# A change to a kernel

A Trainium2 kernel in Tile for eight cores. Each change is traced through the code before it is run; then its result is given, and at the end why.

## The inputs

From the reference program:

~~~python
D_MODEL = 1024
BATCH = 1
SEQ = 256
DEPTH = 2
CONV_WIDTH = 512
CONV_A_K = 3
N_HEADS = 8
HEAD_DIM = 64
ATTN_WIDTH = N_HEADS * HEAD_DIM
ROT_DIM = HEAD_DIM // 4
ROPE_THETA = 500000.0
MOBA_BLOCK = 256
MOBA_TOPK = 3
Q_CHUNK = 64
LRU_WIDTH = 512
LRU_BLOCKS = 8
LRU_BLOCK_DIM = LRU_WIDTH // LRU_BLOCKS
CONV_C_K = 4
LRU_C = 8.0
N_BRANCHES = 3
IN_COLS = 3 * CONV_WIDTH + 3 * ATTN_WIDTH + 2 * LRU_WIDTH + N_BRANCHES * D_MODEL
D_FF = 2816
N_EXPERTS = 8
TOP_K = 2
EXPERT_FF = 3584
EPS = 1e-6
NEG = -1e30
kernel_name = "hybrid_gated_conv_moba_rglru_moe"
_drawn_inputs = setup_float32
def setup_float32(seed: int = 0) -> dict:
    key = jax.random.key(0)
    ks = iter(jax.random.split(key, 32))
    L = DEPTH
    n_dense = (DEPTH + 1) // 2
    n_moe = DEPTH // 2
    def nrm(shape, fan_in):
        return jax.random.normal(next(ks), shape, jnp.float32) * (fan_in ** -0.5)
    def gain(shape):
        return 1.0 + 0.02 * jax.random.normal(next(ks), shape, jnp.float32)
    def bias(shape):
        return 0.02 * jax.random.normal(next(ks), shape, jnp.float32)
    a0 = jax.random.uniform(next(ks), (L, LRU_WIDTH), jnp.float32, 0.9, 0.999)
    return {
        "x": jax.random.normal(next(ks), (BATCH, SEQ, D_MODEL), jnp.float32),
        "norm_mix": gain((L, D_MODEL)),
        "w_in": nrm((L, D_MODEL, IN_COLS), D_MODEL),
        "conv_a_w": nrm((L, CONV_A_K, CONV_WIDTH), CONV_A_K),
        "wo_a": nrm((L, CONV_WIDTH, D_MODEL), CONV_WIDTH),
        "q_norm": gain((L, HEAD_DIM)),
        "k_norm": gain((L, HEAD_DIM)),
        "wo_b": nrm((L, ATTN_WIDTH, D_MODEL), ATTN_WIDTH),
        "conv_c_w": nrm((L, CONV_C_K, LRU_WIDTH), CONV_C_K),
        "conv_c_b": bias((L, LRU_WIDTH)),
        "rg_w_r": nrm((L, LRU_BLOCKS, LRU_BLOCK_DIM, LRU_BLOCK_DIM), LRU_BLOCK_DIM),
        "rg_b_r": bias((L, LRU_WIDTH)),
        "rg_w_i": nrm((L, LRU_BLOCKS, LRU_BLOCK_DIM, LRU_BLOCK_DIM), LRU_BLOCK_DIM),
        "rg_b_i": bias((L, LRU_WIDTH)),
        "rg_lambda": jnp.log(a0 / (1.0 - a0)),
        "wo_c": nrm((L, LRU_WIDTH, D_MODEL), LRU_WIDTH),
        "w_o": nrm((L, D_MODEL, D_MODEL), D_MODEL),
        "norm_ffn": gain((L, D_MODEL)),
        "ffn_w_gate": nrm((n_dense, D_MODEL, D_FF), D_MODEL),
        "ffn_w_up": nrm((n_dense, D_MODEL, D_FF), D_MODEL),
        "ffn_w_down": nrm((n_dense, D_FF, D_MODEL), D_FF),
        "moe_router": nrm((n_moe, D_MODEL, N_EXPERTS), D_MODEL),
        "moe_w_gate": nrm((n_moe, N_EXPERTS, D_MODEL, EXPERT_FF), D_MODEL),
        "moe_w_up": nrm((n_moe, N_EXPERTS, D_MODEL, EXPERT_FF), D_MODEL),
        "moe_w_down": nrm((n_moe, N_EXPERTS, EXPERT_FF, D_MODEL), EXPERT_FF),
    }
def setup_float32(seed=0):
    import zlib
    import numpy as np
    out = dict(_drawn_inputs(seed))
    spreads = {}
    factors = {'q_norm': 4.356, 'k_norm': 6.474, 'rg_b_r': 8.0, 'rg_b_i': 6.767}
    for name, (base, spread) in spreads.items():
        noise = np.random.default_rng([zlib.crc32(name.encode()), seed]).standard_normal(out[name].shape)
        drawn = base * np.exp(spread * noise) if base else spread * noise
        out[name] = __import__('jax').numpy.asarray(drawn.astype(out[name].dtype))
    for name, factor in factors.items():
        out[name] = (out[name] * factor).astype(out[name].dtype)
    return out
def setup_inputs():
    return {k: jnp.asarray(v).astype(jnp.bfloat16) for k, v in setup_float32(0).items()}
~~~

## The kernel

This version passes the check below.

~~~python
from contextlib import ExitStack
import numpy as np
import concourse.bass as bass
from concourse import mybir
from concourse.masks import make_identity, make_causal_mask
BF = mybir.dt.bfloat16
F16 = mybir.dt.float16
F32 = mybir.dt.float32
A = mybir.AluOpType
ACT = mybir.ActivationFunctionType
AX = mybir.AxisListType
C8 = ("core_a", "core_b", "hbm")
GROUPS = [list(range(8))]
def input_shard_spec():
    return {
        "conv_a_w": (None, None, C8),
        "conv_c_w": (None, None, C8),
        "conv_c_b": (None, C8),
        "rg_w_r": (None, C8, None, None),
        "rg_w_i": (None, C8, None, None),
        "rg_b_r": (None, C8),
        "rg_b_i": (None, C8),
        "rg_lambda": (None, C8),
        "wo_a": (None, None, C8),
        "wo_b": (None, None, C8),
        "wo_c": (None, None, C8),
        "w_o": (None, C8, None),
        "ffn_w_gate": (None, None, C8),
        "ffn_w_up": (None, None, C8),
        "ffn_w_down": (None, C8, None),
        "moe_w_gate": (None, C8, None, None),
        "moe_w_up": (None, C8, None, None),
        "moe_w_down": (None, C8, None, None),
    }
def rope_tables():
    inv = 500000.0 ** (-np.arange(0, 16, 2, dtype=np.float64) / 16)
    ang = (np.arange(256)[:, None] * inv[None, :]).T
    c, s = np.cos(ang), np.sin(ang)
    return np.stack([np.concatenate([c, c]), np.concatenate([s, -s])], axis=1).astype(np.float32)
def perm_blocks():
    t = np.zeros((128, 128), np.float16)
    for o in (0, 64):
        for j in range(8):
            t[o + 8 + j, o + j] = 1.0
            t[o + j, o + 8 + j] = 1.0
    return t
def kernel(tc, ins, outs):
    with ExitStack() as es:
        es.enter_context(tc.manual_schedule(engines={mybir.EngineType.SP}))
        _body(tc, ins, outs, es)
def _body(tc, ins, outs, es):
    nc = tc.nc
    V, S, G, T = nc.vector, nc.scalar, nc.gpsimd, nc.tensor
    const = es.enter_context(tc.sbuf_pool(name="const", bufs=1))
    sb = es.enter_context(tc.sbuf_pool(name="sb", bufs=1))
    sb2 = es.enter_context(tc.sbuf_pool(name="sb2", bufs=2))
    big = es.enter_context(tc.sbuf_pool(name="big", bufs=1))
    ps = es.enter_context(tc.psum_pool(name="ps", bufs=8))
    MO, WO, XO, XEND = 0, 81920, 114688, 143360
    YO, YEND = XEND, XEND + 30720
    xcur = [XO]
    def xt(shape, dt, name):
        n = 1
        for v in shape[1:]:
            n *= v
        n *= 4 if dt == F32 else 2
        n = (n + 31) // 32 * 32
        o = xcur[0]
        assert o + n <= XEND, (name, o + n)
        xcur[0] = o + n
        return big.tile(shape, dt, name=name, offset=o)
    def yt(shape, dt, name, off):
        n = 1
        for v in shape[1:]:
            n *= v
        n *= 4 if dt == F32 else 2
        assert YO + off + n <= YEND, name
        return big.tile(shape, dt, name=name, offset=YO + off)
    stream = []
    DEEP = 2.0
    def wdma(out, in_, us):
        i = nc.sync.dma_start(out=out, in_=in_)
        acc = 0.0
        for prev, pus in reversed(stream):
            if acc >= DEEP:
                tc.add_manual_dep(i.ins, prev.ins.name,
                                  mybir.DependencyInfo(mybir.DependencyClass.Sync, mybir.DependencyReason.DATA),
                                  reason="stream depth")
                break
            acc += pus
        if gate_on:
            tc.add_manual_dep(i.ins, gate_on.pop().ins.name,
                              mybir.DependencyInfo(mybir.DependencyClass.Sync, mybir.DependencyReason.DATA),
                              reason="exchange first")
        stream.append((i, us))
        return i
    gate_on = []
    todo = []
    def hold(i):
        gate_on[:] = [i]
    def pump(us):
        done = 0.0
        while todo and done + todo[0][2] <= us + 0.01:
            p = todo.pop(0)
            wdma(*p[:3])
            done += p[2]
        return us - done
    def need(label):
        while any(p[3] == label for p in todo):
            wdma(*todo.pop(0)[:3])
    def pump_all():
        pump(1e9)
    def put(out, in_, us, label=None):
        todo.append((out, in_, us, label))
    def bank(name, dt=F32, n=512, p=128):
        return ps.tile([128, 512 if dt == F32 else 1024], dt, name=name, tag="b")
    H = slice(64, 128)
    order = tc.manual_schedule(engines={mybir.EngineType.DVE, mybir.EngineType.Activation})
    order.__enter__()
    lamr = const.tile([128, 2], BF, name="lamr")
    parm = const.tile([16, 128], BF, name="parm")
    qkg = const.tile([128, 2], BF, name="qkg")
    with nc.allow_non_contiguous_dma(reason="parameter columns"):
        nc.sync.dma_start(out=lamr[H, :], in_=ins["rg_lambda"].rearrange("l c -> c l"))
    x = ins["x"][0]
    x_tok = [xt([128, 1024], BF, "x_tok%d" % i) for i in range(2)]
    for i in range(2):
        wdma(x_tok[i][:], x[128 * i:128 * i + 128, :], 0.8)
    lam = const.tile([128, 4, 2], F32, name="lam")
    pid = nc.sync.partition_id()
    w_in = ins["w_in"]
    wi, wo, wo2 = {}, {}, {}
    def load_win(l):
        wi[l] = [big.tile([128, 8, 2, 64], BF, name="wi%d" % j, offset=WO + 2048 * j) for j in range(7)]
        main = w_in[l, :, 0:4096].rearrange("(k p) (s r c) -> p k s r c", p=128, s=8, r=8)
        for j, s in enumerate((3, 4, 2, 6, 0, 7, 1, 5)):
            put(wi[l][j // 2][:, :, j % 2, :], main[:, :, s, bass.ds(pid, 1), :].rearrange("p k r c -> p k (r c)"), 0.73, "mix")
        gat = w_in[l, :, 4096:7168].rearrange("(k p) (b r c) -> p k b r c", p=128, b=3, r=8)
        for b in range(3):
            put(wi[l][4 + b][:].rearrange("p k a c -> p k (a c)"),
                 gat[:, :, b, bass.ds(pid, 1), :].rearrange("p k r c -> p k (r c)"), 1.46, "mix")
    def load_wo(l):
        wo[l] = sb.tile([128, 3, 4, 128], BF, name="wo")
        for b, n in ((0, "wo_a"), (2, "wo_c"), (1, "wo_b")):
            put(wo[l][:, b], ins[n][l].rearrange("(q j) n -> q j n", j=4), 0.4, "mix")
        wo2[l] = sb.tile([128, 1024], BF, name="wo2")
        put(wo2[l][:], ins["w_o"][l], 0.8, "mix")
    load_win(0)
    pump(3.0)
    x_own = sb.tile([32, 1024], BF, name="x_own")
    nc.sync.dma_start(out=x_own[:], in_=x[bass.ds(pid * 32, 32), :])
    load_wo(0)
    pump_all()
    zeros = const.tile([128, 512], BF, name="zeros")
    V.memset(zeros[:], 0.0)
    def warm(n):
        wb = bank("wb")
        for _ in range(n):
            T.matmul(wb[:], zeros[:, 0:128], zeros[:], start=True, stop=True)
    identb = const.tile([128, 128], BF, name="identb")
    make_identity(nc, identb[:])
    identh = const.tile([128, 128], F16, name="identh")
    identf = const.tile([128, 128], F32, name="identf")
    par = const.tile([48, 128], BF, name="par")
    V.memset(par[:], 0.0)
    rt = nc.inline_tensor(rope_tables(), name="rope_tab")
    rope = const.tile([128, 2, 256], F32, name="rope")
    rgs = [const.tile([128, 2, 256], F32, name="rg%d" % l) for l in range(2)]
    V.memset(rope[:, 0, :], 1.0)
    V.memset(rope[:, 1, :], 0.0)
    with nc.allow_non_contiguous_dma(reason="parameter columns"):
        G.dma_start(out=parm[:], in_=ins["norm_mix"].rearrange("l (k p) -> (l k) p", p=128))
        G.dma_start(out=qkg[0:64, :], in_=ins["q_norm"].rearrange("l c -> c l"))
        G.dma_start(out=qkg[64:128, :], in_=ins["k_norm"].rearrange("l c -> c l"))
    for o in (0, 64):
        G.dma_start(out=rope[o:o + 16, :, :], in_=rt[:])
    G.dma_start(out=par[0:8, 64:128], in_=ins["conv_c_w"].rearrange("l k c -> (l k) c"))
    for l in range(2):
        G.dma_start(out=par[4 * l + 1:4 * l + 4, 0:64], in_=ins["conv_a_w"][l])
    for j, n in enumerate(("conv_c_b", "rg_b_r", "rg_b_i")):
        G.dma_start(out=par[8 + 2 * j:10 + 2 * j, 64:128], in_=ins[n][:, :])
    G.dma_start(out=par[32:48, :], in_=ins["norm_ffn"].rearrange("l (k p) -> (l k) p", p=128))
    pbt = nc.inline_tensor(perm_blocks(), name="perm_blk")
    perm = const.tile([128, 128], F16, name="perm")
    G.dma_start(out=perm[:], in_=pbt[:])
    rgw = const.tile([128, 2, 2, 64], BF, name="rgw")
    for j, n in enumerate(("rg_w_r", "rg_w_i")):
        G.dma_start(out=rgw[64:128, :, j, :], in_=ins[n][:, 0].rearrange("l i c -> i l c"))
    router = const.tile([128, 8, 8], BF, name="router")
    G.dma_start(out=router[:], in_=ins["moe_router"][0].rearrange("(k p) e -> p k e", p=128))
    mask = const.tile([128, 128], BF, name="mask")
    make_causal_mask(nc, mask[:], -1e30)
    ones = const.tile([128, 128], BF, name="ones")
    V.memset(ones[:], 1.0)
    onesf = const.tile([128, 128], F32, name="onesf")
    V.memset(onesf[:], 1.0)
    blk2 = const.tile([128, 2], F32, name="blk2")
    V.memset(blk2[:], 0.0)
    V.memset(blk2[0:64, 0:1], 1.0)
    V.memset(blk2[64:128, 1:2], 1.0)
    tri = const.tile([128, 128], BF, name="tri")
    G.memset(tri[:], 1.0)
    G.affine_select(out=tri[:], in_=tri[:], compare_op=A.is_ge, fill=0.0, base=0, pattern=[[1, 128]], channel_multiplier=-1)
    iot = const.tile([128, 256], F16, name="iot")
    G.iota(iot[:], pattern=[[1, 256]], base=1, channel_multiplier=0, allow_small_or_imprecise_dtypes=True)
    g32 = const.tile([128, 4, 8], F32, name="g32")
    kc = const.tile([128, 3], F32, name="kc")
    for j, v in enumerate((1024 * 1e-6, 64 * 1e-6, 1.0)):
        V.memset(kc[:, j:j + 1], v)
    def rsqrt(out, tmp, in_, j):
        S.activation(tmp, in_, ACT.Sqrt, bias=kc[:, j:j + 1])
        V.reciprocal(out, tmp)
    cur = {}
    def open_block(bufs):
        st = ExitStack()
        cur["cc"] = st.enter_context(tc.collective(replica_groups=GROUPS, shared_outs=[b[:] for b in bufs], sems=len(bufs)))
        cur["st"] = st
        cur["slots"] = list(cur["cc"].sems)
    def close_block():
        cur["st"].close()
    def exchange(dst, src, **kw):
        cc, recv = cur["cc"], cur["slots"].pop(0)
        inc = cc.remote_dma_broadcast_einops(dst, src, remote_sem=recv, **kw)
        cc.wait_inc(recv, inc, acquire=[dst])
    cpos = const.tile([128, 2], F32, name="cpos")
    cneg = const.tile([128, 2], F32, name="cneg")
    qkgain = const.tile([128, 2], F32, name="qkgain")
    warm(14)
    acts = [yt([128, 4, 256], F16, "act%d" % b, 2048 * b) for b in range(3)]
    rcv8 = [yt([128, 8, 256], F16, "rcv8_%d" % i, 14336 + 4096 * i) for i in range(2)]
    hT2 = sb.tile([128, 8, 8, 32], F16, name="hT2")
    hT1 = sb.tile([128, 8, 8, 32], F16, name="hT1")
    open_block(acts + [rcv8[0], hT2, rcv8[1], hT1])
    V.tensor_copy(lam[H, 0, :], lamr[H, :])
    S.activation(lam[H, 1], lam[H, 0], ACT.Abs)
    S.activation(lam[H, 2], lam[H, 1], ACT.Exp, scale=-1.0)
    V.tensor_scalar(lam[H, 2], lam[H, 2], 1.0, None, A.add)
    S.activation(lam[H, 3], lam[H, 2], ACT.Ln)
    V.tensor_copy(identh[:], identb[:])
    ss = sb.tile([128, 2], F32, name="ss")
    rs = sb.tile([128, 2], F32, name="rs")
    junk = xt([128, 1024], F32, "junk")
    hn = [xt([128, 1024], F16, "hn%d" % i) for i in range(2)]
    hT = big.tile([128, 8, 8, 32], F16, name="hT0", offset=MO + 77824)
    for i in range(2):
        V.scalar_tensor_tensor(junk[:], x_tok[i][:], 1.0, x_tok[i][:], A.mult, A.mult, accum_out=ss[:, i:i + 1])
    dmy = sb.tile([128, 1], F32, name="dmy")
    S.activation(dmy[H], lam[H, 3, 0:1], ACT.Sqrt, scale=0.0)
    V.tensor_scalar(lam[H, 1], lam[H, 0], -1.0, 0.0, A.mult, A.max)
    V.tensor_tensor(lam[H, 3], lam[H, 3], lam[H, 1], A.add)
    V.tensor_scalar(cpos[H], lam[H, 3], 4.0, None, A.mult)
    V.tensor_scalar(cneg[H], lam[H, 3], -4.0, None, A.mult)
    pm = bank("pm", BF)
    T.transpose(pm[:, 0:16], parm[:], identb[0:16, 0:16])
    V.tensor_scalar(g32[:, 0:2, :].rearrange("p a b -> p (a b)"), pm[:, 0:16], 32.0, None, A.mult)
    warm(4)
    rsqrt(rs[:], ss[:], ss[:], 0)
    for i in range(2):
        V.tensor_scalar(hn[i][:], x_tok[i][:], rs[:, i:i + 1], None, A.mult)
    V.tensor_scalar(qkgain[:], qkg[:], 8.0, None, A.mult)
    for i in range(2):
        tb = [bank("tb", F16) for _ in range(2)]
        for k in range(8):
            T.transpose(tb[k % 2][:, 128 * (k // 2):128 * (k // 2) + 128], hn[i][:, 128 * k:128 * k + 128], identh[:])
        for k in range(8):
            dst = hT[:, 4 * i:4 * i + 4, k, :]
            src = tb[k % 2][:, 128 * (k // 2):128 * (k // 2) + 128].rearrange("p (r t) -> p r t", r=4)
            if k % 2 == 0:
                V.tensor_scalar(dst, src, g32[:, 0, k:k + 1], None, A.mult)
            else:
                S.activation(dst, src, ACT.Copy, scale=g32[:, 0, k:k + 1])
    for j in range(2):
        V.tensor_scalar(rgs[0][:, j, :], rope[:, j, :], qkgain[:, 0:1], None, A.mult)
    warm(4)
    V.tensor_copy(identf[:], identb[:])
    parT = const.tile([128, 48], F32, name="parT")
    hb = const.tile([128, 4], F32, name="hb")
    diag = const.tile([128, 2, 4, 128], BF, name="diag")
    xT = const.tile([128, 8, 32], F32, name="xT")
    def load_params():
        pp = bank("pp", BF)
        T.transpose(pp[:, 0:48], par[:], identb[0:48, 0:48])
        V.tensor_copy(parT[:], pp[:, 0:48])
        for k in range(4):
            if k < 2:
                V.tensor_scalar(diag[:, 0, k, :], identb[:], parT[:, k:k + 1], None, A.mult)
            else:
                S.activation(diag[:, 0, k, :], identb[:], ACT.Copy, scale=parT[:, k:k + 1])
    def load_late():
        for k in range(4):
            G.tensor_scalar(diag[:, 1, k, :], identb[:], parT[:, 4 + k:5 + k], None, A.mult)
        V.tensor_scalar(g32[:, 2:4, :].rearrange("p a b -> p (a b)"), parT[:, 32:48], 32.0, None, A.mult)
        xb = bank("xb", BF)
        for k in range(8):
            T.transpose(xb[:, 32 * k:32 * k + 32], x_own[:, 128 * k:128 * k + 128], identb[0:32, 0:32])
        V.tensor_copy(xT[:].rearrange("p a b -> p (a b)"), xb[:, 0:256])
    order.__exit__(None, None, None)
    def norm_T(rp, gi, seg=None, dt=F16):
        rp3 = rp[:, 0:256].rearrange("p (a b) -> p a b", a=8)
        sq = sb.tile([128, 8, 32], BF, name="sq")
        S.activation(sq[:].rearrange("p a b -> p (a b)"), rp[:, 0:256], ACT.Square)
        xg = sb.tile([128, 8, 32], F32, name="xg")
        V.tensor_tensor(xg[:], rp3, g32[:, gi, :].unsqueeze(2).broadcast_to([128, 8, 32]), A.mult)
        V.tensor_copy(xT[:].rearrange("p a b -> p (a b)"), rp[:, 0:256])
        sp = bank("sp")
        for k in range(8):
            T.matmul(sp[:, 0:32], ones[:], sq[:, k, :], start=(k == 0), stop=(k == 7))
        warm(13 if gi < 3 else 4)
        rr = sb.tile([128, 32], F32, name="rr")
        rsqrt(rr[:], rr[:], sp[:, 0:32], 0)
        h = sb.tile([128, 8, 32], dt, name="h_own")
        i = V.tensor_tensor(h[:], xg[:], rr[:].unsqueeze(1).broadcast_to([128, 8, 32]), A.mult)
        if seg is not None:
            hold(i)
            pump(seg)
        return h
    def gather_h(h, hT):
        exchange(hT[:].rearrange("p a b c -> p a (b c)"), h[:].rearrange("p b c -> p (b c)"), repeat="R p f -> S p R f")
        return hT
    def send_partials(pb, rcv, c0=0, nb=4, seg=0.0):
        n = 2 * nb
        snd = yt([128, 8, n, 32], F16, "snd%d" % n, 8704 if n == 8 else 14336)
        for i in range(nb):
            dst = snd[:, :, 2 * i:2 * i + 2, :]
            src = pb[i][:].rearrange("p (c s t) -> p s c t", c=2, s=8)
            if i % 2 == 0:
                last = V.tensor_copy(dst, src)
            else:
                S.copy(dst, src)
        rp = bank("rp")
        T.matmul(rp[:, 0:32 * n], identf[:], xT[:, c0:c0 + n, :].rearrange("p a b -> p (a b)"), start=True, stop=False)
        if nb == 4:
            hold(last)
            pump(seg)
            warm(11)
        exchange(rcv[:], snd[:].rearrange("p s c t -> p s (c t)"), rearrange="R p S f -> S p R f")
        return rcv, rp
    def add_partials(rcv, rp, c0=0, nb=4):
        n = 2 * nb
        for r in range(8):
            T.matmul(rp[:, 0:32 * n], identh[:], rcv[:, r, :], start=False, stop=(r == 7))
        return rp
    def mixer(l, hT, seg):
        w = wi[l]
        left = pump(seg[0])
        xcur[0] = XO
        def proj(out, j, k0=0, k1=8):
            for k in range(k0, k1):
                T.matmul(out, w[j][:, k].rearrange("p a c -> p (a c)"), hT[:, :, k, :], start=(k == 0), stop=(k == 7))
        P2 = lambda n, dt=F32: xt([128, 256], dt, n)
        rg = rgs[l]
        U = xt([128, 260], F16, "U")
        G.memset(U[:, 0:3], 0.0)
        gate = xt([128, 3, 256], F16, "gate")
        order = tc.manual_schedule(engines={mybir.EngineType.PE, mybir.EngineType.DVE, mybir.EngineType.Activation})
        order.__enter__()
        b0, b1 = bank("b0"), bank("b1")
        proj(b0[:, 0:256], 0)
        aq, c1, s1 = P2("aq"), P2("c1", F16), P2("s1", F16)
        S.activation(aq[:], b0[:, 0:256], ACT.Square)
        V.tensor_tensor(c1[:], b0[:, 0:256], rg[:, 0, :], A.mult)
        V.tensor_tensor(s1[:], b0[:, 0:256], rg[:, 1, :], A.mult)
        proj(b1[:, 0:256], 1, 0, 5)
        sq4 = bank("sq4")
        for i in range(2):
            T.matmul(sq4[:, 2 * i:2 * i + 2], aq[:, 128 * i:128 * i + 128], blk2[:], start=True, stop=True)
        proj(b1[:, 0:256], 1, 5, 8)
        if l == 0:
            load_params()
        rs4 = xt([128, 2, 2], F32, "rs4")
        S.activation(rs4[:].rearrange("p a b -> p (a b)"), sq4[:, 0:4], ACT.Sqrt, bias=kc[:, 1:2])
        V.reciprocal(rs4[:], rs4[:])
        S.copy(U[64:128, 3:259], b1[64:128, 0:256])
        dmy = sb.tile([128, 1], F32, name="dmy")
        S.activation(dmy[:], rs4[:, 0, 0:1], ACT.Tanh, scale=0.0)
        dg = xt([128, 2, 128], F32, "dg")
        for i in range(2):
            V.tensor_scalar(dg[:, i, :], identf[:], rs4[:, i, 1:2], None, A.mult)
        rsq = xt([128, 2], F32, "rsq")
        V.tensor_scalar(rsq[:], rs4[:, :, 0], 0.125, None, A.mult)
        rot = bank("rot")
        T.matmul(rot[:, 0:256], identh[:], c1[:], start=True, stop=False)
        T.matmul(rot[:, 0:256], perm[:], s1[:], start=False, stop=True)
        cvp = bank("cvp")
        for j in range(4):
            T.matmul(cvp[H, 0:256], diag[H, l, j, 64:128], U[H, j:j + 256], start=(j == 0), stop=(j == 3))
        kb = bank("kb")
        T.matmul(kb[:, 0:256], onesf[:], dg[:].rearrange("p a b -> p (a b)"), start=True, stop=True)
        xch = P2("xch", F16)
        V.tensor_scalar(xch[H], cvp[H, 0:256], parT[H, 8 + l:9 + l], None, A.add)
        qk = xt([64, 2, 256], F16, "qk")
        kr = xt([64, 256], F32, "kr")
        V.tensor_copy(kr[:], rot[64:128, 0:256])
        ri = bank("ri")
        T.matmul(ri[H, 0:256], rgw[H, l, 0, :], xch[H], start=True, stop=True)
        T.matmul(ri[H, 256:512], rgw[H, l, 1, :], xch[H], start=True, stop=True)
        b2 = bank("b2")
        proj(b2[:, 0:256], 2)
        if l == 0:
            V.tensor_scalar(hb[H], parT[H, 10:14], 0.5, None, A.mult)
        tr, ti, aa, th = P2("tr"), P2("ti"), P2("aa"), P2("th")
        S.activation(tr[H], ri[H, 0:256], ACT.Tanh, scale=0.5, bias=hb[H, l:l + 1])
        S.activation(aa[H], tr[H], ACT.Exp, scale=cneg[H, l:l + 1], bias=cneg[H, l:l + 1])
        S.activation(th[H], tr[H], ACT.Tanh, scale=cpos[H, l:l + 1], bias=cpos[H, l:l + 1])
        S.activation(ti[H], ri[H, 256:512], ACT.Tanh, scale=0.5, bias=hb[H, 2 + l:3 + l])
        V.tensor_tensor(qk[:, 1, :], kr[:], kb[0:64, 0:256], A.mult)
        V.tensor_copy(qk[:, 0, :], rot[0:64, 0:256])
        sc = bank("sc")
        scs = [sc[:, 0:128], sc[:, 128:384]]
        T.matmul(scs[0], qk[:, 0, 0:128], qk[:, 1, 0:128], start=True, stop=False)
        T.matmul(scs[0], identb[:], mask[:], start=False, stop=True)
        T.matmul(scs[1][:, 0:128], qk[:, 0, 128:256], qk[:, 1, 0:128], start=True, stop=True)
        T.matmul(scs[1][:, 128:256], qk[:, 0, 128:256], qk[:, 1, 128:256], start=True, stop=False)
        T.matmul(scs[1][:, 128:256], identb[:], mask[:], start=False, stop=True)
        xg_ = P2("xg_")
        V.tensor_copy(xg_[:], b2[:, 0:256])
        gi_, gt = P2("gi"), P2("gt")
        G.tensor_tensor(gt[H], xg_[H], xg_[H], A.mult)
        G.tensor_scalar(gt[H], gt[H], 0.044715, 1.0, A.mult, A.add)
        G.tensor_tensor(gi_[H], gt[H], xg_[H], A.mult)
        mx = xt([128, 2], F32, "mx")
        pe = xt([128, 384], F16, "pe")
        ph = xt([128, 384], F16, "ph")
        sm = xt([128, 2], F32, "sm")
        rng = [(0, 128), (128, 384)]
        for i in range(2):
            V.tensor_reduce(mx[:, i:i + 1], scs[i], AX.X, A.max)
            V.tensor_scalar(mx[:, i:i + 1], mx[:, i:i + 1], rsq[:, i:i + 1], -1.0, A.mult, A.mult)
        V.tensor_tensor(U[0:64, 3:259], b1[0:64, 0:256], xg_[0:64], A.mult)
        for i in range(2):
            a, b = rng[i]
            S.activation(pe[:, a:b], scs[i], ACT.Exp, scale=rsq[:, i:i + 1], bias=mx[:, i:i + 1], accum_out=sm[:, i:i + 1])
        S.activation(gt[H], gi_[H], ACT.Tanh, scale=0.7978845608028654)
        b3 = bank("b3")
        proj(b3[:, 0:256], 3)
        a2 = P2("a2")
        V.tensor_tensor(a2[H], aa[H], aa[H], A.mult)
        V.scalar_tensor_tensor(th[H], a2[H], 1.0, th[H], A.add, A.mult)
        vT = P2("vT", F16)
        V.tensor_copy(vT[64:128], b3[64:128, 0:256])
        for i in range(2):
            a, b = rng[i]
            V.reciprocal(sm[:, i:i + 1], sm[:, i:i + 1])
            V.tensor_scalar(ph[:, a:b], pe[:, a:b], sm[:, i:i + 1], None, A.mult)
        S.activation(th[H], th[H], ACT.Sqrt, scale=0.25)
        gs0 = bank("gs0")
        proj(gs0[:, 0:256], 4)
        cva = bank("cva")
        for j in range(1, 4):
            T.matmul(cva[0:64, 0:256], diag[0:64, l, j, 0:64], U[0:64, j:j + 256], start=(j == 1), stop=(j == 3))
        tp = bank("tp", F16)
        for i in range(2):
            T.transpose(tp[:, 512 + 64 * i:576 + 64 * i], vT[64:128, 128 * i:128 * i + 128], identh[64:128, 64:128])
        ba = xt([64, 256], F32, "ba")
        V.tensor_copy(ba[:], b3[0:64, 0:256])
        vt = xt([128, 2, 64], F16, "vt")
        V.tensor_copy(vt[:].rearrange("p a b -> p (a b)"), tp[:, 512:640])
        ya = xt([64, 256], F16, "ya")
        G.tensor_scalar(ti[H], ti[H], 1.0, None, A.add)
        G.tensor_tensor(ti[H], ti[H], xch[H], A.mult)
        G.tensor_scalar(gt[H], gt[H], 1.0, None, A.add)
        G.tensor_tensor(gt[H], gt[H], xg_[H], A.mult)
        proj(gs0[:, 256:512], 5, 0, 4)
        for j in range(3):
            T.transpose(tp[:, 128 * j:128 * j + 128], ph[:, 128 * j:128 * j + 128], identh[:])
        proj(gs0[:, 256:512], 5, 4, 8)
        pT = xt([128, 384], F16, "pT")
        V.tensor_copy(pT[:], tp[:, 0:384])
        i_a = V.scalar_tensor_tensor(ya[:], cva[0:64, 0:256], 0.5, ba[:], A.mult, A.mult)
        ob = bank("ob")
        T.matmul(ob[0:64, 0:128], vt[:, 0, :], pT[:, 0:128], start=True, stop=True)
        T.matmul(ob[0:64, 128:256], vt[:, 0, :], pT[:, 128:256], start=True, stop=False)
        T.matmul(ob[0:64, 128:256], vt[:, 1, :], pT[:, 256:384], start=False, stop=True)
        yb = xt([64, 256], F16, "yb")
        V.tensor_tensor(th[H], th[H], ti[H], A.mult)
        i_b = V.tensor_scalar(yb[:], ob[0:64, 0:256], 0.5, None, A.mult)
        gs1 = bank("gs1")
        proj(gs1[:, 0:256], 6)
        hs = P2("hs")
        V.tensor_tensor_scan(hs[H], aa[H], th[H], 0.0, A.mult, A.add)
        yc = P2("yc", F16)
        i_c = V.scalar_tensor_tensor(yc[H], hs[H], 0.25, gt[H], A.mult, A.mult)
        S.activation(gate[:, 0:2, :].rearrange("p a b -> p (a b)"), gs0[:], ACT.Tanh, scale=0.5)
        S.activation(gate[:, 2, :], gs1[:, 0:256], ACT.Tanh, scale=0.5)
        dmy = sb.tile([128, 1], F32, name="dmy")
        S.activation(dmy[:], gate[:, 2, 0:1], ACT.Sqrt, scale=0.0, bias=kc[:, 1:2])
        if l == 0:
            load_late()
            load_win(1)
            for c in range(2, 4):
                load_gu(c)
            load_wo(1)
            for c in range(4, 10):
                load_gu(c)
        else:
            for c in range(12, 14):
                load_gu(c)
        order.__exit__(None, None, None)
        m = yt([128, 256], F32, "m", 6144)
        mt = yt([128, 256], F32, "mt", 7168)
        mh = yt([128, 256], F16, "mh", 8192)
        for n, (b, src) in enumerate(((0, ya[:]), (1, yb[:]), (2, yc[H]))):
            at = acts[b]
            hold((i_a, i_b, i_c)[n])
            pump(seg[1 + n])
            exchange(at[:], src, repeat="R (p j) f -> S (R p) j f", sizes={"p": 16})
            yp = bank("yp")
            for j in range(4):
                T.matmul(yp[:, 0:256], wo[l][:, b, j, :], at[:, j, :], start=(j == 0), stop=(j == 3))
            if n < 2:
                warm(2)
            if n == 0:
                V.scalar_tensor_tensor(m[:], gate[:, b, :], 1.0, yp[:, 0:256], A.add, A.mult)
            else:
                V.scalar_tensor_tensor(mt[:], gate[:, b, :], 1.0, yp[:, 0:256], A.add, A.mult)
                V.tensor_tensor(mh[:] if n == 2 else m[:], m[:], mt[:], A.add)
        if l == 1:
            load_md(0)
            load_md(1)
        pb = [bank("pb%d" % i) for i in range(4)]
        for c in range(8):
            T.matmul(pb[c // 2][:, 256 * (c % 2):256 * (c % 2) + 256], wo2[l][:, 128 * c:128 * c + 128], mh[:], start=True, stop=True)
        return add_partials(*send_partials(pb, rcv8[0], seg=seg[4]))
    vpid = V.partition_id()
    mgw, muw, mdw = {}, {}, {}
    mg = ins["moe_w_gate"][0, 0].rearrange("(k p) f -> p k f", p=128)
    mu = ins["moe_w_up"][0, 0].rearrange("(k p) f -> p k f", p=128)
    md = ins["moe_w_down"][0, 0].rearrange("(k p) n -> p k n", p=128)
    def load_gu(c):
        o = MO + 8192 * c if c < 10 else WO + 16384 + 8192 * (c - 10) if c < 12 else WO + 8192 * (c - 12)
        mgw[c] = big.tile([128, 8, 256], BF, name="mg%d" % c, offset=o)
        muw[c] = big.tile([128, 8, 256], BF, name="mu%d" % c, offset=o + 4096)
        for t, src in ((mgw[c], mg), (muw[c], mu)):
            for k in (0, 4):
                put(t[:, k:k + 4], src[:, k:k + 4, 256 * c:256 * c + 256], 0.8)
    def load_md(h):
        for q in range(7):
            mdw[h, q] = big.tile([128, 4, 256], BF, name="md%d_%d" % (h, q), offset=(XO, MO)[h // 2] + 14336 * (h % 2) + 2048 * q)
            put(mdw[h, q][:], md[:, 4 * q:4 * q + 4, 256 * h:256 * h + 256], 0.8)
    fg = big.tile([128, 8, 352], BF, name="fg", offset=WO + 14336)
    fu = big.tile([128, 8, 352], BF, name="fu", offset=WO + 19968)
    fd = big.tile([128, 3, 1024], BF, name="fd", offset=WO + 25600)
    for w_, n in ((fg, "ffn_w_gate"), (fu, "ffn_w_up")):
        for k in (0, 4):
            put(w_[:, k:k + 4], ins[n][0].rearrange("(k p) f -> p k f", p=128)[:, k:k + 4], 1.1, "ffn")
    put(fd[:, 0:2, :], ins["ffn_w_down"][0, 0:256].rearrange("(k p) n -> p k n", p=128), 1.6, "ffn")
    put(fd[0:96, 2, :], ins["ffn_w_down"][0, 256:352], 0.6, "ffn")
    for c in range(2):
        load_gu(c)
    rp = mixer(0, hT, (6.8, 0.0, 0.0, 4.8, 4.0))
    for j in range(2):
        G.tensor_scalar(rgs[1][:, j, :], rope[:, j, :], qkgain[:, 1:2], None, A.mult)
    hT = gather_h(norm_T(rp, 2, 11.4), hT2)
    need("ffn")
    act = yt([128, 3, 256], F16, "fact", 12800)
    FT = [(0, 128), (128, 128), (256, 96)]
    for j, (f0, fn) in enumerate(FT):
        gu = bank("gu")
        for k in range(8):
            T.matmul(gu[0:fn, 0:256], fg[:, k, f0:f0 + fn], hT[:, :, k, :], start=(k == 0), stop=(k == 7))
        for k in range(8):
            T.matmul(gu[0:fn, 256:512], fu[:, k, f0:f0 + fn], hT[:, :, k, :], start=(k == 0), stop=(k == 7))
        tg = sb2.tile([128, 256], F32, name="tg")
        S.activation(tg[0:fn], gu[0:fn, 0:256], ACT.Silu)
        V.tensor_tensor(act[0:fn, j, :], tg[0:fn], gu[0:fn, 256:512], A.mult)
    pb = [bank("pd%d" % i) for i in range(4)]
    for j, (f0, fn) in enumerate(FT):
        for c in range(8):
            T.matmul(pb[c // 2][:, 256 * (c % 2):256 * (c % 2) + 256], fd[0:fn, j, 128 * c:128 * c + 128], act[0:fn, j, :],
                     start=(j == 0 and c % 2 == 0), stop=(j == 2), skip_group_check=True)
    dmy = sb.tile([128, 1], F32, name="dmy")
    S.activation(dmy[0:96], act[0:96, 2, 0:1], ACT.Sqrt, scale=0.0, bias=kc[0:96, 1:2])
    rp = add_partials(*send_partials(pb, rcv8[1], seg=4.0))
    for c in range(10, 12):
        load_gu(c)
    hall = yt([128, 2, 1032], F16, "hall", 18432)
    hT = gather_h(norm_T(rp, 1, 12.6), hT1)
    close_block()
    open_block(acts + [rcv8[0], hall])
    need("mix")
    rp = mixer(1, hT, (0.0, 0.8, 0.0, 4.8, 6.4))
    h3 = norm_T(rp, 3)
    dmy = sb.tile([128, 1], F32, name="dmy")
    S.activation(dmy[:], h3[:, 0, 0:1], ACT.Silu, scale=0.0)
    lg = bank("lg")
    for k in range(8):
        T.matmul(lg[0:32, 0:8], h3[:, k, :], router[:, k, :], start=(k == 0), stop=(k == 7))
    htp = [bank("htp%d" % i, F16) for i in range(2)]
    for k in range(8):
        T.transpose(htp[k // 4][0:32, 128 * (k % 4):128 * (k % 4) + 128], h3[:, k, :], identh[:])
    lgs = sb.tile([32, 8], F32, name="lgs")
    top = sb.tile([32, 8], F32, name="top")
    wt = sb.tile([32, 4], F32, name="wt")
    eq = sb.tile([32, 8], F32, name="eq")
    comb = sb.tile([32, 8], F32, name="comb")
    hown = yt([32, 1032], F16, "hown", 6144)
    with tc.manual_schedule(engines={mybir.EngineType.DVE, mybir.EngineType.Activation}):
        V.tensor_copy(lgs[:], lg[0:32, 0:8])
        V.max(top[:], lgs[:])
        V.tensor_tensor(wt[:, 0:1], top[:, 0:1], top[:, 1:2], A.subtract)
        S.activation(wt[:, 1:2], wt[:, 0:1], ACT.Tanh, scale=0.5)
        S.copy(hown[:, 0:512], htp[0][0:32, 0:512])
        V.tensor_scalar(eq[:], lgs[:], top[:, 0:1], 0.5, A.is_equal, A.mult)
        V.tensor_scalar(comb[:], lgs[:], top[:, 1:2], 0.5, A.is_equal, A.mult)
        V.scalar_tensor_tensor(comb[:], wt[:, 0:1].broadcast_to([32, 8]), 0.0, comb[:], A.is_gt, A.mult)
        V.tensor_scalar(wt[:, 2:3], wt[:, 1:2], 1.0, None, A.add)
        V.tensor_scalar(wt[:, 3:4], wt[:, 1:2], -1.0, 1.0, A.mult, A.add)
        V.tensor_scalar(comb[:], comb[:], wt[:, 3:4], None, A.mult)
        i_h = V.scalar_tensor_tensor(hown[:, 1024:1032], eq[:], wt[:, 2:3], comb[:], A.mult, A.add)
        V.tensor_copy(hown[:, 512:1024], htp[1][0:32, 0:512])
    hold(i_h)
    exchange(hall[:], hown[:], repeat="R (p j) f -> S (R p) j f", sizes={"p": 16})
    close_block()
    gus = [bank("gus%d" % i) for i in range(4)]
    for g in gus:
        T.matmul(g[:], zeros[:, 0:128], zeros[:], start=True, stop=True)
    warm(6)
    pump_all()
    own_h = hall[:, :, bass.ds(vpid + 1024, 1)].rearrange("p j o -> p (j o)")
    msk = sb.tile([128, 2], BF, name="msk")
    V.tensor_scalar(msk[:], own_h, 0.0, None, A.is_gt)
    own = sb.tile([128, 2], F32, name="own")
    V.tensor_copy(own[:], own_h)
    pc = bank("pc")
    T.matmul(pc[:, 0:1], tri[:], msk[:, 0:1], start=True, stop=True)
    T.matmul(pc[:, 1:2], tri[:], msk[:, 1:2], start=True, stop=False)
    T.matmul(pc[:, 1:2], ones[:], msk[:, 0:1], start=False, stop=True)
    T.matmul(pc[:, 2:3], ones[:], msk[:, 0:1], start=True, stop=False)
    T.matmul(pc[:, 2:3], ones[:], msk[:, 1:2], start=False, stop=True)
    warm(3)
    cnt = sb.tile([128, 1], mybir.dt.int32, name="cnt")
    V.tensor_scalar(cnt[:], pc[:, 2:3], 1.0, None, A.max)
    pos = sb.tile([128, 2], F32, name="pos")
    V.tensor_tensor(pos[:], pc[:, 0:2], msk[:], A.mult)
    sel = sb.tile([128, 2, 256], BF, name="sel")
    selw = sb.tile([128, 2, 256], F16, name="selw")
    for i in range(2):
        V.tensor_scalar(sel[:, i, :], iot[:], pos[:, i:i + 1], None, A.is_equal)
        V.tensor_scalar(selw[:, i, :], iot[:], pos[:, i:i + 1], own[:, i:i + 1], A.is_equal, A.mult)
    n_reg = T.value_load(cnt[0:1, 0:1], min_val=1, max_val=256)
    sreg = T.shape_register(0)
    T.move_shape([sreg], [[(1, n_reg)]])
    hg = yt([128, 8, 256], BF, "hg", 22560)
    for k in range(8):
        for j in range(2):
            T.matmul(gus[k // 2][:, 256 * (k % 2):256 * (k % 2) + 256].shape_from_register(sreg), hall[:, j, 128 * k:128 * k + 128],
                     sel[:, j, :].shape_from_register(sreg), start=(j == 0), stop=(j == 1))
        if k % 2 == 1:
            dst = hg[:, k - 1:k + 1, :].rearrange("p a b -> p (a b)")
            if k % 4 == 1:
                V.tensor_copy(dst, gus[k // 2][:])
            else:
                S.copy(dst, gus[k // 2][:])
    swt = sb.tile([128, 2, 256], F16, name="swt")
    sw = bank("sw", F16)
    for a in range(2):
        for i in range(2):
            T.transpose(sw[:, 256 * a + 128 * i:256 * a + 128 * i + 128], selw[:, i, 128 * a:128 * a + 128], identh[:])
    for a in range(2):
        V.tensor_copy(swt[:, a, :].rearrange("p (q j) -> p j q", j=2), sw[:, 256 * a:256 * a + 256].rearrange("p (j q) -> p j q", j=2))
    mact = yt([128, 28, 256], BF, "mact", 0)
    for f in range(28):
        c, o = f // 2, 128 * (f % 2)
        gu = gus[f % 4]
        for w_, z in ((mgw[c], 0), (muw[c], 256)):
            for k in range(8):
                T.matmul(gu[:, z:z + 256].shape_from_register(sreg), w_[:, k, o:o + 128], hg[:, k, :].shape_from_register(sreg),
                         start=(k == 0), stop=(k == 7))
        tg = sb2.tile([128, 256], F32, name="tgm")
        S.activation(tg[:], gu[:, 0:256], ACT.Silu)
        V.tensor_tensor(mact[:, f, :], tg[:], gu[:, 256:512], A.mult)
    load_md(2)
    load_md(3)
    pump_all()
    xo = sb.tile([128, 8, 32], BF, name="xo")
    def down(h, steps=()):
        if h == 3:
            bk = [bank("acc%d" % d) for d in range(2)]
            acc = [b[:, 0:256] for b in bk]
        else:
            bk = [bank("acc")]
            acc = [bk[0][:, 0:256], bk[0][:, 256:512]]
        for b in bk:
            V.memset(b[:], 0.0)
        steps = dict(steps)
        for f in range(28):
            for d in range(2):
                T.matmul(acc[d].shape_from_register(sreg),
                         mdw[h, f // 4][:, f % 4, 128 * d:128 * d + 128], mact[:, f, :].shape_from_register(sreg),
                         start=(f == 0 and (d == 0 or h == 3)), stop=(f == 27), skip_group_check=True)
            if f in steps:
                steps[f]()
        return acc if h == 3 else bk[0]
    st = {}
    def take(h, acc):
        ot = yt([128, 2, 256], F16, "ot%d" % (h % 2), 20480 + 1024 * (h % 2))
        if h == 3:
            V.tensor_copy(ot[:, 0, :], acc[0])
            S.copy(ot[:, 1, :], acc[1])
        else:
            S.copy(ot[:].rearrange("p a b -> p (a b)"), acc[:])
        st[h] = ot
    def turn(h):
        os_ = yt([128, 2, 256], F16, "os%d" % (h % 2), 22528 + 1024 * (h % 2))
        tb = [bank("to%d" % a, F16) for a in range(1 + (h == 3))]
        to = [tb[0][:, 0:256], tb[-1][:, 256:512]]
        for a in range(2):
            for d in range(2):
                T.transpose(to[a][:, 128 * d:128 * d + 128], st[h][:, d, 128 * a:128 * a + 128], identh[:])
        if h == 3:
            V.tensor_copy(os_[:, 0, :], to[0])
            S.copy(os_[:, 1, :], to[1])
        else:
            V.tensor_copy(os_[:].rearrange("p a b -> p (a b)"), tb[0][:, 0:512])
        st[h] = os_
    def scatter(h):
        pf = [bank("pf%d" % d) for d in range(2)]
        snd = yt([128, 8, 2, 32], F16, "sndq%d" % (h % 2), 14336 + 1024 * (h % 2))
        for d in range(2):
            for a in range(2):
                T.matmul(pf[d][:, 0:256], st[h][:, a, 128 * d:128 * d + 128], swt[:, a, :], start=(a == 0), stop=(a == 1))
            src = pf[d][:, 0:256].rearrange("p (s t) -> p s t", s=8)
            if d == 0:
                V.tensor_copy(snd[:, :, d, :], src)
            else:
                S.copy(snd[:, :, d, :], src)
        rp = bank("rp")
        T.matmul(rp[:, 0:64], identf[:], xT[:, 2 * h:2 * h + 2, :].rearrange("p a b -> p (a b)"), start=True, stop=False)
        exchange(rcvq[h][:], snd[:].rearrange("p s c t -> p s (c t)"), rearrange="R p S f -> S p R f")
        st[h] = rp
    def output(h):
        rp = st[h]
        for r in range(8):
            T.matmul(rp[:, 0:64], identh[:], rcvq[h][:, r, :], start=False, stop=(r == 7))
        V.tensor_copy(xo[:, 2 * h:2 * h + 2, :].rearrange("p a b -> p (a b)"), rp[:, 0:64])
        fo = bank("fo", BF)
        for c in range(2):
            T.transpose(fo[0:32, 128 * c:128 * c + 128], xo[:, 2 * h + c, :], identb[:])
        fs = sb.tile([32, 256], BF, name="fs%d" % h)
        V.tensor_copy(fs[:], fo[0:32, 0:256])
        exchange(fall[h][:], fs[:], repeat="R p f -> S p R f")
        nc.sync.dma_start(out=outs[0][0][:, 256 * h:256 * h + 256].rearrange("(r t) d -> t r d", t=32), in_=fall[h][:])
    rcvq = [yt([128, 8, 64], F16, "rcvq%d" % h, 16384 + 1024 * h) for h in range(4)]
    fall = [big.tile([32, 8, 256], BF, name="fall%d" % h, offset=WO + 4096 * h) for h in range(4)]
    open_block(rcvq + fall)
    take(0, down(0))
    for h in range(1, 4):
        take(h, down(h, ((9, lambda: turn(h - 1)), (18, lambda: scatter(h - 1)), (22, lambda: h > 2 and output(h - 3)))))
    turn(3)
    scatter(3)
    for h in range(1, 4):
        output(h)
    close_block()
~~~

## The check

Each version is built for the chip and then run in the instruction-level simulator with its race detector on. The run must end, and the outputs must be finite and agree with the reference within bounds. A version can fail by a data race, a semaphore race, a deadlock, NaN or inf, wrong values, a read of memory that it has not written, or a refusal by the build. The simulator fills memory that was never written with NaN and refuses most reads of bytes that still belong to an earlier tile. Tile gives a tile its slot at its first write; tiles of one tag take their slots in the order in which the code first writes them, while other ready work may be reordered; a deadlock over slots is found when the kernel is built. The race detector takes semaphore waits and drains, with what follows from them, as order. Queue order serves between TensorE's matmuls and transposes, except in the row-tile case below; on another engine it does not order a compute instruction's write after an earlier compute instruction's read, whatever the distance. It also counts as data races, when nothing orders them, two engines on one PSUM bank and 32-partition quadrant, reads included; two matmuls from different row tiles of one tiling mode into one bank and quadrant; and two Pool instructions in which different Q7 cores both read or both write the same 16 partitions, the cores being counted from each operand's start partition. A wait on an engine's compute instruction covers its earlier compute instructions. Most reads of SBUF or PSUM bytes last written under another tensor's name are refused, padding included.

## Change 1, to the kernel above

~~~diff
--- before.py
+++ after.py
@@ -536,7 +536,9 @@
     def load_md(h):
         for q in range(7):
             mdw[h, q] = big.tile([128, 4, 256], BF, name="md%d_%d" % (h, q), offset=(XO, MO)[h // 2] + 14336 * (h % 2) + 2048 * q)
-            put(mdw[h, q][:], md[:, 4 * q:4 * q + 4, 256 * h:256 * h + 256], 0.8)
+            for k in (0, 2) if h == 3 and q == 6 else (0,):
+                n = 2 if h == 3 and q == 6 else 4
+                put(mdw[h, q][:, k:k + n], md[:, 4 * q + k:4 * q + k + n, 256 * h:256 * h + 256], 0.2 * n)
     fg = big.tile([128, 8, 352], BF, name="fg", offset=WO + 14336)
     fu = big.tile([128, 8, 352], BF, name="fu", offset=WO + 19968)
     fd = big.tile([128, 3, 1024], BF, name="fd", offset=WO + 25600)
@@ -628,8 +630,11 @@
     T.matmul(pc[:, 2:3], ones[:], msk[:, 0:1], start=True, stop=False)
     T.matmul(pc[:, 2:3], ones[:], msk[:, 1:2], start=False, stop=True)
     warm(3)
-    cnt = sb.tile([128, 1], mybir.dt.int32, name="cnt")
-    V.tensor_scalar(cnt[:], pc[:, 2:3], 1.0, None, A.max)
+    cnt = sb.tile([128, 2], mybir.dt.int32, name="cnt")
+    V.tensor_scalar(cnt[:, 0:1], pc[:, 2:3], 1.0, None, A.max)
+    over = sb.tile([128, 1], F32, name="over")
+    V.tensor_scalar(over[:], pc[:, 2:3], 128.0, 256.0, A.is_gt, A.mult)
+    V.tensor_scalar(cnt[:, 1:2], over[:], 1.0, None, A.max)
     pos = sb.tile([128, 2], F32, name="pos")
     V.tensor_tensor(pos[:], pc[:, 0:2], msk[:], A.mult)
     sel = sb.tile([128, 2, 256], BF, name="sel")
@@ -669,49 +674,40 @@
         tg = sb2.tile([128, 256], F32, name="tgm")
         S.activation(tg[:], gu[:, 0:256], ACT.Silu)
         V.tensor_tensor(mact[:, f, :], tg[:], gu[:, 256:512], A.mult)
+    n_over = T.value_load(cnt[0:1, 1:2], min_val=1, max_val=256)
+    oreg = T.shape_register(0)
+    T.move_shape([oreg], [[(1, n_over)]])
+    stack = const.tile([128, 16], F16, name="stack")
+    G.tensor_tensor(stack[:], identh[:, 0:16], identh[:, 16:32], A.add)
+    for r in range(2, 8):
+        G.tensor_tensor(stack[:], stack[:], identh[:, 16 * r:16 * r + 16], A.add)
     load_md(2)
     load_md(3)
     pump_all()
     xo = sb.tile([128, 8, 32], BF, name="xo")
     def down(h, steps=()):
-        if h == 3:
-            bk = [bank("acc%d" % d) for d in range(2)]
-            acc = [b[:, 0:256] for b in bk]
-        else:
-            bk = [bank("acc")]
-            acc = [bk[0][:, 0:256], bk[0][:, 256:512]]
-        for b in bk:
-            V.memset(b[:], 0.0)
-        steps = dict(steps)
+        acc = bank("acc")
+        V.memset(acc[:], 0.0)
         for f in range(28):
             for d in range(2):
-                T.matmul(acc[d].shape_from_register(sreg),
+                T.matmul(acc[:, 256 * d:256 * d + 256].shape_from_register(sreg),
                          mdw[h, f // 4][:, f % 4, 128 * d:128 * d + 128], mact[:, f, :].shape_from_register(sreg),
-                         start=(f == 0 and (d == 0 or h == 3)), stop=(f == 27), skip_group_check=True)
+                         start=(f == 0 and d == 0), stop=(f == 27), skip_group_check=True)
             if f in steps:
                 steps[f]()
-        return acc if h == 3 else bk[0]
+        return acc
     st = {}
     def take(h, acc):
         ot = yt([128, 2, 256], F16, "ot%d" % (h % 2), 20480 + 1024 * (h % 2))
-        if h == 3:
-            V.tensor_copy(ot[:, 0, :], acc[0])
-            S.copy(ot[:, 1, :], acc[1])
-        else:
-            S.copy(ot[:].rearrange("p a b -> p (a b)"), acc[:])
+        S.copy(ot[:].rearrange("p a b -> p (a b)"), acc[:])
         st[h] = ot
     def turn(h):
         os_ = yt([128, 2, 256], F16, "os%d" % (h % 2), 22528 + 1024 * (h % 2))
-        tb = [bank("to%d" % a, F16) for a in range(1 + (h == 3))]
-        to = [tb[0][:, 0:256], tb[-1][:, 256:512]]
+        to = bank("to", F16)
         for a in range(2):
             for d in range(2):
-                T.transpose(to[a][:, 128 * d:128 * d + 128], st[h][:, d, 128 * a:128 * a + 128], identh[:])
-        if h == 3:
-            V.tensor_copy(os_[:, 0, :], to[0])
-            S.copy(os_[:, 1, :], to[1])
-        else:
-            V.tensor_copy(os_[:].rearrange("p a b -> p (a b)"), tb[0][:, 0:512])
+                T.transpose(to[:, 256 * a + 128 * d:256 * a + 128 * d + 128], st[h][:, d, 128 * a:128 * a + 128], identh[:])
+        V.tensor_copy(os_[:].rearrange("p a b -> p (a b)"), to[:, 0:512])
         st[h] = os_
     def scatter(h):
         pf = [bank("pf%d" % d) for d in range(2)]
@@ -729,6 +725,7 @@
         exchange(rcvq[h][:], snd[:].rearrange("p s c t -> p s (c t)"), rearrange="R p S f -> S p R f")
         st[h] = rp
     def output(h):
+        fs = sb.tile([32, 256], BF, name="fs%d" % h)
         rp = st[h]
         for r in range(8):
             T.matmul(rp[:, 0:64], identh[:], rcvq[h][:, r, :], start=False, stop=(r == 7))
@@ -736,18 +733,58 @@
         fo = bank("fo", BF)
         for c in range(2):
             T.transpose(fo[0:32, 128 * c:128 * c + 128], xo[:, 2 * h + c, :], identb[:])
-        fs = sb.tile([32, 256], BF, name="fs%d" % h)
         V.tensor_copy(fs[:], fo[0:32, 0:256])
         exchange(fall[h][:], fs[:], repeat="R p f -> S p R f")
         nc.sync.dma_start(out=outs[0][0][:, 256 * h:256 * h + 256].rearrange("(r t) d -> t r d", t=32), in_=fall[h][:])
-    rcvq = [yt([128, 8, 64], F16, "rcvq%d" % h, 16384 + 1024 * h) for h in range(4)]
-    fall = [big.tile([32, 8, 256], BF, name="fall%d" % h, offset=WO + 4096 * h) for h in range(4)]
+    def down_last(steps):
+        acc = [bank("acc%d" % a) for a in range(2)]
+        V.memset(acc[1][:, 0:256], 0.0)
+        for f in range(28):
+            w_ = mdw[3, f // 4][:, f % 4, :]
+            T.matmul(acc[0][:, 0:256], mact[:, f, 0:128], w_, start=(f == 0), stop=(f == 27))
+            T.matmul(acc[1][:, 0:256].shape_from_register(oreg), mact[:, f, 128:256], w_.shape_from_register(oreg),
+                     start=(f == 0), stop=(f == 27))
+            if f in steps:
+                steps[f]()
+        return acc
+    def scatter_last(acc):
+        ol = yt([128, 2, 256], F16, "ot1", 20480 + 1024)
+        S.copy(ol[:, 0, :], acc[0][:, 0:256])
+        V.tensor_copy(ol[:, 1, :], acc[1][:, 0:256])
+        pf = [bank("pf%d" % d) for d in range(2)]
+        snd = yt([128, 2, 256], F16, "sndq1", 14336 + 1024)
+        for b in range(2):
+            for a in range(2):
+                T.matmul(pf[b][:, 0:256], swt[:, a, :].rearrange("p (s b i) -> p b s i", b=2, i=16)[:, b], ol[:, a, :],
+                         start=(a == 0), stop=(a == 1))
+            if b == 0:
+                V.tensor_copy(snd[:, b, :], pf[b][:, 0:256])
+            else:
+                S.copy(snd[:, b, :], pf[b][:, 0:256])
+        exchange(rcvq[3][:], snd[:], rearrange="R (S p) b f -> S (R p) b f", sizes={"p": 16})
+    def residual_last():
+        st[3] = [bank("rl%d" % b) for b in range(2)]
+        for b in range(2):
+            for c in range(2):
+                T.matmul(st[3][b][0:16, 128 * c:128 * c + 128], xT[:, 6 + c, 16 * b:16 * b + 16], identf[:],
+                         start=(c == 0), stop=False, skip_group_check=True)
+    def output_last():
+        fs = sb.tile([16, 2, 256], BF, name="fs3")
+        for b in range(2):
+            T.matmul(st[3][b][0:16, 0:256], stack[:], rcvq[3][:, b, :], start=False, stop=True, skip_group_check=True)
+        V.tensor_copy(fs[:, 0, :], st[3][0][0:16, 0:256])
+        S.copy(fs[:, 1, :], st[3][1][0:16, 0:256])
+        exchange(fall[3][:], fs[:], repeat="R p b f -> S p R b f")
+        nc.sync.dma_start(out=outs[0][0][:, 768:1024].rearrange("(r b p) d -> p r b d", b=2, p=16), in_=fall[3][:])
+    rcvq = [yt([128, 8, 64] if h < 3 else [128, 2, 256], F16, "rcvq%d" % h, 16384 + 1024 * h) for h in range(4)]
+    fall = [big.tile([32, 8, 256] if h < 3 else [16, 8, 2, 256], BF, name="fall%d" % h, offset=WO + 4096 * h) for h in range(4)]
     open_block(rcvq + fall)
     take(0, down(0))
-    for h in range(1, 4):
-        take(h, down(h, ((9, lambda: turn(h - 1)), (18, lambda: scatter(h - 1)), (22, lambda: h > 2 and output(h - 3)))))
-    turn(3)
-    scatter(3)
-    for h in range(1, 4):
-        output(h)
+    for h in range(1, 3):
+        take(h, down(h, {9: lambda: turn(h - 1), 18: lambda: scatter(h - 1)}))
+    with tc.manual_schedule(engines={mybir.EngineType.PE, mybir.EngineType.DVE, mybir.EngineType.Activation}):
+        acc = down_last({3: lambda: output(0), 5: lambda: turn(2), 10: lambda: scatter(2), 17: residual_last, 21: lambda: output(1)})
+        scatter_last(acc)
+        output(2)
+        output_last()
     close_block()
~~~

### Trace

1. Hunks in order.
 - `load_md`: tile (h=3, q=6) now arrives as two DMAs of 2 rows (0.4 each).
 - `cnt` grows to [128,2], and a new `over` holds 256 or 0.
 - New `n_over`, `oreg`, and const tile `stack` [128,16] F16, built on G.
 - `down`, `take` and `turn` lose their h==3 branches.
 - `fs` moves to the top of `output`.
 - New `down_last` (banks acc0, acc1), `scatter_last` (pf0, pf1, ot1, sndq1), `residual_last` (rl0, rl1) and `output_last` (fs3 [16,2,256]).
 - `rcvq[3]` becomes [128,2,256] and `fall[3]` becomes [16,8,2,256].
 - The last column block runs under a manual order of PE, DVE and Activation.

2. `load_md`. For h=3, q=6, k=0 gives rows 0:2 from md rows 24:26, and k=2 gives rows 2:4 from 26:28. All four rows are written before f=24..27 read them. Other tiles keep n=4 at 0.8. Closed.

3. `cnt`. The values are 256 or 1 (`A.is_gt, A.mult`, then `A.max`), inside `max_val=256`. Column 0 is unchanged, and both columns are written before their loads.

4. Does `down_last` compute the right values? acc0 takes slots 0..127 as output partitions and 256 channels as moving columns. Slots past the count must be finite: `gus` was filled by zero matmuls, and later register-shaped matmuls touch only the first n columns, so `hg` and `mact` are 0 there. acc1 is memset over 0:256. With count ≤ 128, one column is written with 0; with more, all 256 are written. The values hold if the two shape registers are distinct.

5. `sreg = T.shape_register(0)` and `oreg = T.shape_register(0)`: does the argument name a physical register? If so, `move_shape([oreg]...)` comes before `down(0)` and would change what `shape_from_register(sreg)` means there. The Trainium skill does not say, and no printed line defines the argument. It stays a doubt on an unseen line.

6. `scatter_last`. The stationary view `"p (s b i) -> p b s i"` at b has column s*16+i for token 32s+16b+i. The result row is that token, summed over both slot halves. The exchange `"R (S p) b f -> S (R p) b f"` sends source partitions 16S..16S+15 to partitions 16R..16R+15 on core S. `stack[k,i]` is 1 where k%16 == i (eight identity slices summed), so `stack`.T @ `rcvq[3]` sums over senders. Correct.

7. `residual_last`. In rl0, c=0 starts and clears the bank's bits, writing columns 0:128. c=1 without start finds clear bits and overwrites 128:256. The stack matmul then adds on all 256 columns. The Trainium skill's PSUM page states this: a matmul without first_mm adds where the bit is set and overwrites where it is clear. No other start touches that bank meanwhile. The sums hold.

8. Output. `fall[3]` at [p, r, b, d] goes to row 32r+16b+p through `"(r b p) d -> p r b d"`. It is filled entirely by eight senders of [16,2,256]. It now takes 8192 bytes, WO+12288 to WO+20480, running 4096 bytes into mg10. mg10's last reader is f=21, before mu13's last reader, which the old extent already met. Its readers end earlier than those of bytes already shared.

9. PSUM slots, 8 of tag "b". At f=21, rp1, rp2, acc0, acc1, rl0, rl1 and fo are live, which is 7. In `scatter_last`, after rp1 and fo go, rp2, rl0, rl1, acc0, acc1, pf0 and pf1 make 7. acc1 is first written by the memset and acc0 by the matmul, in code order. No slot cycle appears.

10. Manual order. PE meets output(0) at f=3, scatter(2) at f=10 and output(1) at f=21. Each awaits an earlier send, and every core has the same order. DVE and Activation follow the same code order. acc0/acc1, pf0/pf1 and rl0/rl1 each split S and V between different banks. No circular wait and no collision is visible.

11. `stack` on G: SBUF operands, all from partition 0, dependencies tracked. `sndq1` and `ot1` keep 1024 bytes and are fully rewritten under their new tiles before being read. Legal.

12. Space, bytes per partition, each tile rounded to 32. Names act as tags (both `rgs` tiles stay live in a bufs=1 pool).
 - big: highest end is `hg`, 143360+22560+4096 = 170016.
 - const before: small tables and identities through `par` 2656; rope and rgs 6144 (8800); perm, rgw, router, mask, ones, onesf 1920 (10720); blk2, tri, iot, g32, kc and three columns 1056 (11776); parT, hb, diag, xT 3296, giving 15072.
 - sb before: x_own, wo, wo2, hT1, hT2 15360; ss, rs, dmy 96; sq, xg, rr, h_own 2176; five router tiles 160; msk, own, cnt, pos 128; sel, selw, swt 3072; xo 512; four fs 2048, giving 23552.
 - sb2: tg and tgm, two slots each, 4096.
 The total before is 212736.

13. The limit: the Trainium skill's SBUF page gives 224 KiB active less 16 KiB of DMA-descriptor scratch, so about 212,800. The passing kernel leaves about 100 bytes. Growth: `stack` 32, `over` 32, `cnt` still 32, `fs3` from 512 to 1024 (+512), so 576 in all. The new total is 213312, about 500 bytes over. Does a removed tile pay it back? The removed branches held only PSUM banks and views of big; fs0..fs2 and xo remain. Moving `fs` to the top of `output` frees nothing. The page writes the usable figure as approximate, so a little doubt remains about the exact limit.

14. Weighing. The arithmetic of the new tail, its exchange layout, bank use and ordering all hold on the printed lines. The shape register doubt would surface as wrong values, but only after a build. The space sum is met first and does not depend on a schedule: 213312 bytes against about 212,800. The forecast is a build refusal for lack of SBUF space, with moderate confidence because the margin is a few hundred bytes.

Verdict before the run: the build refuses it (chance of passing: 40 in 100).

### Result

The version was refused by the build.

~~~text
AssertionError: matmul: the stationary operand (lhsT) lowers to [[512, 128], [32, 8], [1, 16]], which must be a [K, M] pattern with exactly one free dimension (got 3 dims including the partition dim); slice or rearrange lhsT so its free dims merge (the compiler back end: "RHS AP can only have one free dimension")
~~~

## Trying a fix

The message names the first matmul of `scatter_last`. Its lhsT, a slice of `"p (s b i) -> p b s i"`, lowers to partition step 512, then 8 runs at step 32 and 16 elements at step 1. Because each b owns alternate blocks of 16 columns, s and i cannot merge into one free dimension. The change introduced this view. The repair here gives each b 128 adjacent columns without another tile, so `swt` itself is filled in order (b s i). `scatter` streams it as a moving operand and now restores token order in its two PSUM evacuations. No other printed stationary operand has this shape. Step 13 of the trace also counts SBUF about 500 bytes over; moving `fs3` to finished `hg` bytes removes 1024 bytes from `sb`.

~~~diff
--- before.py
+++ after.py
@@ -663,5 +663,7 @@
             T.transpose(sw[:, 256 * a + 128 * i:256 * a + 128 * i + 128], selw[:, i, 128 * a:128 * a + 128], identh[:])
     for a in range(2):
-        V.tensor_copy(swt[:, a, :].rearrange("p (q j) -> p j q", j=2), sw[:, 256 * a:256 * a + 256].rearrange("p (j q) -> p j q", j=2))
+        for b in range(2):
+            V.tensor_copy(swt[:, a, 128 * b:128 * b + 128].rearrange("p (s i j) -> p j s i", s=8, j=2),
+                          sw[:, 256 * a:256 * a + 256].rearrange("p (j s b i) -> p b j s i", j=2, s=8, b=2)[:, b])
     mact = yt([128, 28, 256], BF, "mact", 0)
     for f in range(28):
@@ -716,9 +718,10 @@
             for a in range(2):
                 T.matmul(pf[d][:, 0:256], st[h][:, a, 128 * d:128 * d + 128], swt[:, a, :], start=(a == 0), stop=(a == 1))
-            src = pf[d][:, 0:256].rearrange("p (s t) -> p s t", s=8)
+            src = pf[d][:, 0:256].rearrange("p (b s i) -> p s b i", b=2, s=8)
+            dst = snd[:, :, d, :].rearrange("p s (b i) -> p s b i", b=2)
             if d == 0:
-                V.tensor_copy(snd[:, :, d, :], src)
+                V.tensor_copy(dst, src)
             else:
-                S.copy(snd[:, :, d, :], src)
+                S.copy(dst, src)
         rp = bank("rp")
         T.matmul(rp[:, 0:64], identf[:], xT[:, 2 * h:2 * h + 2, :].rearrange("p a b -> p (a b)"), start=True, stop=False)
@@ -756,5 +759,5 @@
         for b in range(2):
             for a in range(2):
-                T.matmul(pf[b][:, 0:256], swt[:, a, :].rearrange("p (s b i) -> p b s i", b=2, i=16)[:, b], ol[:, a, :],
+                T.matmul(pf[b][:, 0:256], swt[:, a, 128 * b:128 * b + 128], ol[:, a, :],
                          start=(a == 0), stop=(a == 1))
             if b == 0:
@@ -770,5 +773,5 @@
                          start=(c == 0), stop=False, skip_group_check=True)
     def output_last():
-        fs = sb.tile([16, 2, 256], BF, name="fs3")
+        fs = yt([16, 2, 256], BF, "fs3", 24576)
         for b in range(2):
             T.matmul(st[3][b][0:16, 0:256], stack[:], rcvq[3][:, b, :], start=False, stop=True, skip_group_check=True)
~~~

Each stationary slice is now 128 columns at step 1. Token 32s+16b+2i+j lands at column 128b+16s+2i+j, and both evacuations restore 32s+16b+i, with three free dimensions as in `send_partials`. SBUF by the trace's count falls to 212288 of about 212,800. `fs3` overlaps only `hg`, whose readers finished before. The remaining risk is step 5: two calls of `T.shape_register(0)` may name one register, which would give wrong values. Layout support in the new exchanges is a smaller risk. Chance of passing: 62 in 100.

The patched version gave wrong values.

~~~text
AssertionError: relative error 2.284244e-01 > 2e-2
assert 0.22842441874956487 < 0.02
~~~

### A second try, on top of the first

The first fault is gone: the build accepts the stationary slices, and the values now show a fault that it hid, the doubt of step 5. The change's `oreg = T.shape_register(0)` repeats the index of `sreg`; the argument is likely the register's number. `move_shape([oreg], ...)` stands before `down(0)`, and `over` makes `n_over` 1 on a core with at most 128 tokens. `down(0)` to `down(2)` then fill only slot 0 of 256, so 768 of 1024 output columns lose nearly all of the expert term. The message's 0.228 suits that loss: the residual survives, and `down_last` is complete. Recounting the permuted `swt`, both evacuations, `stack` and the exchanges finds no other error. `sreg` must keep the token count until `down(2)` ends, so `oreg` needs another register; moving the load later would rest on matmul order.

~~~diff
--- before.py
+++ after.py
@@ -678,5 +678,5 @@
         V.tensor_tensor(mact[:, f, :], tg[:], gu[:, 256:512], A.mult)
     n_over = T.value_load(cnt[0:1, 1:2], min_val=1, max_val=256)
-    oreg = T.shape_register(0)
+    oreg = T.shape_register(1)
     T.move_shape([oreg], [[(1, n_over)]])
     stack = const.tile([128, 16], F16, name="stack")
~~~

With its own register, `sreg` keeps the count for `down(0)` to `down(2)`, while `oreg` holds 1 or 256 for acc1 alone. No tile, bank or semaphore is added. The risk is the unseen definition of `shape_register`: if its argument is not a register number, or 1 is not offered, the build may refuse it or the values stay wrong. The size of the error speaks for the shared register. Chance of passing: 82 in 100.

The patched version passed the check.

The last run bears out that two calls of `shape_register(0)` shared one register, since only that argument changed; that the argument is a register number remains a guess at an unseen definition. The patch cures both faults and gives up no part of the change. No run tested alone whether moving `fs3` was needed. The moving view in `scatter` was another place to restore token order. The patched version was not run on a chip.

## Why change 1 failed

Outside `perf_mode=DoubleRow`, a stationary operand must lower to a [K, M] pattern with one free dimension; the rule comes from the message. Before the change `swt` was only a moving operand, taken as the plain `swt[:, a, :]`, and every printed stationary slice merged into one free step, so nothing broke the rule.

The second rule is that a shape register which later matmuls still read must not be left loaded for another purpose when they read it. The original held a single one, loaded once with the token count, so nothing could change its meaning before the last `down`.

On a chip. The build refuses this version, so no program exists and nothing reaches a chip.

The trace in hindsight. The forecast of a refusal was right, by a wrong cause: the trace blamed SBUF space, while the build refused the stationary operand of `scatter_last`.

Step 6 computed the column index s*16+i correctly but never tested the view as lhsT. Step 14's "The space sum is met first" is false; the operand assertion came first.

Steps 12 and 13 rest on the limit and the tile rounding. Their overflow is not settled, because the patched version moves `fs3` out of `sb` and so never meets that total.

Step 5's doubt about `shape_register(0)` was a real fault. Step 14 rightly said that it would surface as wrong values after a build, and the two runs, which differ only in that argument, separate it.

To carry over. When a change makes a strided, rearranged view the stationary operand of a matmul, write out its step and count pairs and check that the free ones merge into one. When it adds a second shape register, give it its own index while the first is still read.
